# Rescheduling the background work around the S5 tail, the split-product U/V projections and the gMLP mixing

A Trainium2 kernel in Tile, reviewed for correctness before it was run.

## The reference

~~~python
import math
import jax, jax.numpy as jnp
from jax import lax
import numpy as np
D_MODEL = 1024
BATCH = 1
SEQ = 1024
DEPTH = 1
MEM_LEN = 256
EPS = 1e-6
GM_WIDTH = D_MODEL
GM_CHUNK = 128
GM_GROUP_CH = 128
GM_GROUPS = GM_WIDTH // GM_GROUP_CH
S5_WIDTH = D_MODEL // 2
S5_GROUP_CH = 16
S5_GROUPS = S5_WIDTH // S5_GROUP_CH
S5_STATE = 64
CA_HEADS = 4
CA_HEAD_DIM = D_MODEL // CA_HEADS
FFN_HIDDEN = ((8 * D_MODEL + 3 * 256 - 1) // (3 * 256)) * 256
IN_COLS = 2 * GM_WIDTH + S5_WIDTH + 2 * D_MODEL
SPLIT_POINTS = (2 * GM_WIDTH, 2 * GM_WIDTH + S5_WIDTH, 2 * GM_WIDTH + S5_WIDTH + D_MODEL)
kernel_name = 'hybrid_gmlp_s5_memxattn_block'
def rms_norm(x, g):
    xf = x.astype(jnp.float32)
    y = xf * lax.rsqrt(jnp.mean(xf * xf, axis=-1, keepdims=True) + EPS)
    return (y * g.astype(jnp.float32)).astype(x.dtype)
def layer_norm(x, g, b):
    xf = x.astype(jnp.float32)
    mu = jnp.mean(xf, axis=-1, keepdims=True)
    xc = xf - mu
    y = xc * lax.rsqrt(jnp.mean(xc * xc, axis=-1, keepdims=True) + EPS)
    return (y * g.astype(jnp.float32) + b.astype(jnp.float32)).astype(x.dtype)
def gmlp_branch(z, ln_g, ln_b, w_s, b_s):
    bsz, seq, _ = z.shape
    z = jax.nn.gelu(z)
    u, v = jnp.split(z, 2, axis=-1)
    v = layer_norm(v, ln_g, ln_b)
    v = v.reshape(bsz, seq // GM_CHUNK, GM_CHUNK, GM_GROUPS, GM_GROUP_CH)
    mask = jnp.tril(jnp.ones((GM_CHUNK, GM_CHUNK), dtype=bool))
    w = jnp.where(mask[None], w_s, jnp.zeros((), w_s.dtype))
    sv = jnp.einsum('gts,bnsgc->bntgc', w, v) + b_s.T[:, :, None]
    return u * sv.reshape(bsz, seq, GM_WIDTH)
def _ssm_combine(e1, e2):
    a1r, a1i, b1r, b1i = e1
    a2r, a2i, b2r, b2i = e2
    ar = a2r * a1r - a2i * a1i
    ai = a2r * a1i + a2i * a1r
    br = a2r * b1r - a2i * b1i + b2r
    bi = a2r * b1i + a2i * b1r + b2i
    return (ar, ai, br, bi)
def s5_branch(u, lam_re, lam_im, log_step, b_re, b_im, c_re, c_im, d, w_glu):
    f32 = jnp.float32
    dt = u.dtype
    bsz, seq, _ = u.shape
    uf = u.astype(f32).reshape(bsz, seq, S5_GROUPS, S5_GROUP_CH)
    lr = lam_re.astype(f32)
    li = lam_im.astype(f32)
    step = jnp.exp(log_step.astype(f32))[:, None]
    mag = jnp.exp(lr * step)
    ab_re = mag * jnp.cos(li * step)
    ab_im = mag * jnp.sin(li * step)
    den = lr * lr + li * li
    nr = ab_re - 1.0
    co_re = (nr * lr + ab_im * li) / den
    co_im = (ab_im * lr - nr * li) / den
    br_ = b_re.astype(f32)
    bi_ = b_im.astype(f32)
    bb_re = co_re[..., None] * br_ - co_im[..., None] * bi_
    bb_im = co_re[..., None] * bi_ + co_im[..., None] * br_
    bu_re = jnp.einsum('bsgh,gph->bsgp', uf, bb_re)
    bu_im = jnp.einsum('bsgh,gph->bsgp', uf, bb_im)
    a_re = jnp.broadcast_to(ab_re, (seq, S5_GROUPS, S5_STATE))
    a_im = jnp.broadcast_to(ab_im, (seq, S5_GROUPS, S5_STATE))
    def scan_one(br, bi):
        _, _, sr, si = lax.associative_scan(_ssm_combine, (a_re, a_im, br, bi), axis=0)
        return sr, si
    s_re, s_im = jax.vmap(scan_one)(bu_re, bu_im)
    y = (jnp.einsum('bsgp,ghp->bsgh', s_re, c_re.astype(f32))
         - jnp.einsum('bsgp,ghp->bsgh', s_im, c_im.astype(f32))
         + d.astype(f32) * uf)
    y = jax.nn.gelu(y.reshape(bsz, seq, S5_WIDTH))
    y = y * jax.nn.sigmoid(y @ w_glu.astype(f32))
    return y.astype(dt)
def cross_attention(h, mem_n, w_q, w_kv, w_o):
    bsz, seq, _ = h.shape
    q = (h @ w_q).reshape(bsz, seq, CA_HEADS, CA_HEAD_DIM)
    k, v = jnp.split(mem_n @ w_kv, 2, axis=-1)
    k = k.reshape(bsz, -1, CA_HEADS, CA_HEAD_DIM)
    v = v.reshape(bsz, -1, CA_HEADS, CA_HEAD_DIM)
    s = jnp.einsum('bshd,bmhd->bhsm', q, k).astype(jnp.float32) * (CA_HEAD_DIM ** -0.5)
    p = jax.nn.softmax(s, axis=-1).astype(h.dtype)
    o = jnp.einsum('bhsm,bmhd->bshd', p, v).reshape(bsz, seq, D_MODEL)
    return o @ w_o
def swiglu(h, w_gu, w_down):
    g, u = jnp.split(h @ w_gu, 2, axis=-1)
    return (jax.nn.silu(g) * u) @ w_down
def setup_inputs(seed: int = 0) -> dict:
    key = jax.random.key(seed)
    ks = jax.random.split(key, 32)
    L = DEPTH
    f32 = jnp.float32
    def nrm(k, shape, scale):
        return jax.random.normal(k, shape, f32) * scale
    def gain(k, shape):
        return 1.0 + 0.01 * jax.random.normal(k, shape, f32)
    lam_re = -0.5 * jnp.exp(0.05 * jax.random.normal(ks[8], (L, S5_GROUPS, S5_STATE), f32))
    lam_im = (math.pi * jnp.arange(S5_STATE, dtype=f32))[None, None, :] + 0.01 * jax.random.normal(ks[9], (L, S5_GROUPS, S5_STATE), f32)
    log_step = jax.random.uniform(ks[10], (L, S5_GROUPS), f32, math.log(1e-3), math.log(1e-1))
    return {
        'x': jax.random.normal(ks[0], (BATCH, SEQ, D_MODEL), f32),
        'mem': jax.random.normal(ks[1], (BATCH, MEM_LEN, D_MODEL), f32),
        'g_mix_pre': gain(ks[2], (L, D_MODEL)),
        'w_in': nrm(ks[3], (L, D_MODEL, IN_COLS), D_MODEL ** -0.5),
        'gm_ln_g': gain(ks[4], (L, GM_WIDTH)),
        'gm_ln_b': nrm(ks[5], (L, GM_WIDTH), 0.01),
        'gm_w_s': nrm(ks[6], (L, GM_GROUPS, GM_CHUNK, GM_CHUNK), GM_CHUNK ** -0.5),
        'gm_b_s': gain(ks[7], (L, GM_GROUPS, GM_CHUNK)),
        's5_lam_re': lam_re,
        's5_lam_im': lam_im,
        's5_log_step': log_step,
        's5_b_re': nrm(ks[11], (L, S5_GROUPS, S5_STATE, S5_GROUP_CH), (2 * S5_GROUP_CH) ** -0.5),
        's5_b_im': nrm(ks[12], (L, S5_GROUPS, S5_STATE, S5_GROUP_CH), (2 * S5_GROUP_CH) ** -0.5),
        's5_c_re': nrm(ks[13], (L, S5_GROUPS, S5_GROUP_CH, S5_STATE), (2 * S5_STATE) ** -0.5),
        's5_c_im': nrm(ks[14], (L, S5_GROUPS, S5_GROUP_CH, S5_STATE), (2 * S5_STATE) ** -0.5),
        's5_d': nrm(ks[15], (L, S5_GROUPS, S5_GROUP_CH), 1.0),
        's5_w_glu': nrm(ks[16], (L, S5_WIDTH, S5_WIDTH), S5_WIDTH ** -0.5),
        'w_br_gm': nrm(ks[17], (L, GM_WIDTH, D_MODEL), GM_WIDTH ** -0.5),
        'w_br_s5': nrm(ks[18], (L, S5_WIDTH, D_MODEL), S5_WIDTH ** -0.5),
        'w_mix_out': nrm(ks[19], (L, D_MODEL, D_MODEL), D_MODEL ** -0.5),
        'g_mix_post': gain(ks[20], (L, D_MODEL)),
        'g_ca_pre': gain(ks[21], (L, D_MODEL)),
        'g_mem': gain(ks[22], (L, D_MODEL)),
        'ca_w_q': nrm(ks[23], (L, D_MODEL, D_MODEL), D_MODEL ** -0.5),
        'ca_w_kv': nrm(ks[24], (L, D_MODEL, 2 * D_MODEL), D_MODEL ** -0.5),
        'ca_w_o': nrm(ks[25], (L, D_MODEL, D_MODEL), D_MODEL ** -0.5),
        'g_ca_post': gain(ks[26], (L, D_MODEL)),
        'g_ffn_pre': gain(ks[27], (L, D_MODEL)),
        'ffn_w_gu': nrm(ks[28], (L, D_MODEL, 2 * FFN_HIDDEN), D_MODEL ** -0.5),
        'ffn_w_down': nrm(ks[29], (L, FFN_HIDDEN, D_MODEL), FFN_HIDDEN ** -0.5),
        'g_ffn_post': gain(ks[30], (L, D_MODEL)),
    }
def reference(x, mem, g_mix_pre, w_in, gm_ln_g, gm_ln_b, gm_w_s, gm_b_s,
              s5_lam_re, s5_lam_im, s5_log_step, s5_b_re, s5_b_im, s5_c_re, s5_c_im,
              s5_d, s5_w_glu, w_br_gm, w_br_s5, w_mix_out, g_mix_post,
              g_ca_pre, g_mem, ca_w_q, ca_w_kv, ca_w_o, g_ca_post,
              g_ffn_pre, ffn_w_gu, ffn_w_down, g_ffn_post):
    for l in range(DEPTH):
        h = rms_norm(x, g_mix_pre[l])
        z = h @ w_in[l]
        z_gm, z_s5, z_ga, z_gb = jnp.split(z, SPLIT_POINTS, axis=-1)
        y_gm = gmlp_branch(z_gm, gm_ln_g[l], gm_ln_b[l], gm_w_s[l], gm_b_s[l])
        y_s5 = s5_branch(z_s5, s5_lam_re[l], s5_lam_im[l], s5_log_step[l],
                         s5_b_re[l], s5_b_im[l], s5_c_re[l], s5_c_im[l], s5_d[l], s5_w_glu[l])
        merged = (jax.nn.sigmoid(z_ga) * (y_gm @ w_br_gm[l])
                  + jax.nn.sigmoid(z_gb) * (y_s5 @ w_br_s5[l]))
        x = x + rms_norm(merged @ w_mix_out[l], g_mix_post[l])
        hc = rms_norm(x, g_ca_pre[l])
        mem_n = rms_norm(mem, g_mem[l])
        x = x + rms_norm(cross_attention(hc, mem_n, ca_w_q[l], ca_w_kv[l], ca_w_o[l]), g_ca_post[l])
        hf = rms_norm(x, g_ffn_pre[l])
        x = x + rms_norm(swiglu(hf, ffn_w_gu[l], ffn_w_down[l]), g_ffn_post[l])
    return x
_drawn_inputs = setup_inputs
def setup_inputs(seed=0):
    import zlib
    import numpy as np
    out = dict(_drawn_inputs(seed))
    spreads = {}
    factors = {'g_mix_pre': 5.482,
     'gm_ln_g': 8.0,
     'gm_ln_b': 8.0,
     'gm_b_s': 8.0,
     's5_lam_re': 200.0,
     's5_lam_im': 85.096,
     's5_log_step': 88.744,
     's5_b_re': 164.112,
     's5_b_im': 151.128,
     's5_c_re': 160.192,
     's5_c_im': 155.336,
     'g_mix_post': 7.378,
     'g_ca_pre': 8.0,
     'g_mem': 5.845,
     'g_ca_post': 200.0,
     'g_ffn_pre': 200.0,
     'g_ffn_post': 200.0}
    for name, (base, spread) in spreads.items():
        noise = np.random.default_rng([zlib.crc32(name.encode()), seed]).standard_normal(out[name].shape)
        drawn = base * np.exp(spread * noise) if base else spread * noise
        out[name] = __import__('jax').numpy.asarray(drawn.astype(out[name].dtype))
    for name, factor in factors.items():
        out[name] = (out[name] * factor).astype(out[name].dtype)
    return out
~~~

## The kernel before

This version passed the check below.

Parts that the change does not touch are left out, as marked.

~~~python
import math
from contextlib import ExitStack
import concourse.bass as bass
import concourse.tile as tile
from concourse import mybir
from concourse._compat import with_exitstack
from concourse.masks import make_identity
F = mybir.dt.float32
R = mybir.dt.float32r
BF = mybir.dt.bfloat16
I32 = mybir.dt.int32
AF = mybir.ActivationFunctionType
ALU = mybir.AluOpType
AX = mybir.AxisListType
P = 128
D = 1024
SEQ = 1024
MEM = 256
EPS = 1e-6
NG = 32
NST = 64
CH = 16
HID = 2816
NACT = 38
NWS = 8
NRAW = 3
LOOK = 3
NTAIL = 6
S5Y = (1, 1, 1, 2, 1, 1, 1, 2, 1, 1, 1, 1)
SIDES = ("A11", "S1", "S2", "S4", "A12", "S3", "A22")
MAGIC = 12582912.0
class Builder:
    def __init__(self, ctx, tc, ins):
        self.tc, self.nc, self.ins = tc, tc.nc, ins
        self.cp = ctx.enter_context(tc.tile_pool(name="cp", bufs=1))
        self.act = ctx.enter_context(tc.tile_pool(name="act", bufs=NACT))
        self.wr = ctx.enter_context(tc.tile_pool(name="wr", bufs=NRAW))
        self.ws = ctx.enter_context(tc.tile_pool(name="ws", bufs=NWS))
        self.pp = ctx.enter_context(tc.tile_pool(name="pp", bufs=8, space=bass.MemoryType.PSUM))
        self.dr = ctx.enter_context(tc.tile_pool(name="dr", bufs=1, space=bass.MemoryType.DRAM))
        self.jk = ctx.enter_context(tc.tile_pool(name="jk", bufs=2))
        self.stp = ctx.enter_context(tc.tile_pool(name="stp", bufs=8))
# ... lines 43 to 49 left out
    def slot(self, dt=F):
        return self.act.tile([P, 1024], dt, name="act", tag="act")
    def bank(self):
        return self.pp.tile([P, 512], F, name="ps", tag="ps")
    def bg(self, gen, delay=1):
        self.queue.append([self.now + delay, gen])
    def sub(self):
        self.now += 1
        for q in list(self.queue):
# ... lines 59 to 72 left out
    def load(self):
        while self.nd < self.bar and self.nd < self.nsp + NRAW:
            src, shape = self.plan[self.nd][1:]
            t = self.wr.tile([P, 1024], F, name="wr", tag="wr")
# ... lines 77 to 80 left out
    def split(self):
        self.load()
        t = self.raws.pop(self.nsp)
        hi = self.ws.tile([P, 1024], R, name="ws", tag="ws")
        lo = self.ws.tile([P, 1024], R, name="ws", tag="ws")
# ... lines 86 to 178 left out
    def s5_params_a(self):
# ... lines 180 to 190 left out
        self.dT = self.cp.tile([CH, NG], F, name="dT", tag="dT")
# ... lines 192 to 347 left out
    def s5_a(self, b):
        g = slice(4 * b, 4 * b + 4)
        S = self.s5s[b] = {}
# ... lines 351 to 466 left out
    def mm3(self, ps, a, b, first, last, more=False):
        self.mm(ps, a[0], b[0], first, False, more)
        self.mm(ps, a[0], b[1], False, False, more)
        self.mm(ps, a[1], b[0], False, last, more)
    def put(self, dst, src):
        self.nc.scalar.copy(dst[0], src)
        self.nc.vector.tensor_tensor(out=dst[1], in0=src, in1=dst[0].bitcast(F), op=ALU.subtract)
    def put_scaled(self, dst, src, col):
        self.nc.scalar.mul(dst[0], src, col)
        self.stt(dst[1], src, col, dst[0].bitcast(F), ALU.mult, ALU.subtract)
    def pair(self):
        return self.slot(R), self.slot(R)
    def tblock(self, ps, w, c, xs, n=8, every=2):
# ... lines 480 to 501 left out
    def newst(self):
        return self.stp.tile([P, 64], F, name="st", tag="st")
    def square(self, src, col, n=1024):
        j = self.jk.tile([P, 1024], BF, name="jk", tag="jk", bufs=1)
        self.nc.scalar.activation(out=j[:, 0:n], in_=src, func=AF.Square, accum_out=col)
    def bcast(self, src):
        t = self.slot()
        self.nc.sync.dma_start(t, src.partition_broadcast(P))
        return t
    def turn(self, xs, gi, dst, ks=range(8)):
        for k in ks:
            ps = self.bank()
            for t, x in enumerate(xs):
                self.nc.tensor.transpose(ps[:, t * 128:t * 128 + 128], x[:, k * 128:k * 128 + 128], self.ident)
            self.put_scaled(dst(k), ps[:, 0:128 * len(xs)], self.gc[:, gi * 8 + k:gi * 8 + k + 1])
            yield 1
    def halves(self):
        return [[None] * 4, [None] * 4]
    def hv(self, tt, half, k, new=False):
        if tt[half][k // 2] is None:
            assert new
            tt[half][k // 2] = self.pair()
        o = (k % 2) * 512
        return tuple(x[:, o:o + 512] for x in tt[half][k // 2])
    def consts(self):
        nc, i = self.nc, self.ins
        self.ident = self.cp.tile([P, P], F, name="ident", tag="ident")
        make_identity(nc, self.ident)
        g = self.cp.tile([32, P], F, name="grow", tag="grow")
        for j, n in enumerate(("g_mix_pre", "g_ca_pre", "g_ffn_pre", "g_mem")):
            nc.sync.dma_start(g[8 * j:8 * j + 8], i[n][0].rearrange("(k p) -> k p", p=P))
        self.gc = self.cp.tile([P, 32], F, name="gc", tag="gc")
        ps = self.bank()
        nc.tensor.transpose(ps[:, 0:32], g, self.ident[0:32, 0:32])
        nc.vector.tensor_copy(self.gc, ps[:, 0:32])
    def make_plan(self):
        i, pl = self.ins, self.plan
        T = lambda key, w, c, n=128: pl.append((key, w[:, c:c + n].rearrange("(k p) c -> p k c", p=P), (w.shape[0] // P, n)))
        N = lambda key, w, c, kp: pl.append((key, w[256 * kp:256 * kp + 256, c:c + 512].rearrange("(k p) c -> p k c", p=P), (2, 512)))
# ... lines 541 to 569 left out
    def start(self):
        nc, i = self.nc, self.ins
        mem, x = i["mem"][0], i["x"][0]
        self.kvd = self.dr.tile([4, P, 1024], F, name="kvd", tag="kvd")
# ... lines 574 to 587 left out
        self.ts(ms[1], ms[1], r[:, 1:2], ALU.mult)
        mt = [self.pair(), self.pair()]
        mv = lambda k: tuple(s[:, (k % 4) * 256:(k % 4) * 256 + 256] for s in mt[k // 4])
        for _ in self.turn(ms, 3, mv):
            pass
        ms = None
        self.hT = [self.pair() for _ in range(8)]
        hs = self.hs = lambda half: lambda k: tuple(s[:, half * 512:half * 512 + 512] for s in self.hT[k])
        def xgen():
            for half in range(2):
# ... lines 598 to 601 left out
                if not half:
                    lx(1)
                r = self.rms(st, 4)
                for t in range(4):
                    self.ts(xs[4 * half + t], xs[4 * half + t], r[:, t:t + 1], ALU.mult)
                yield 4
                yield from self.turn(xs[4 * half:4 * half + 4], 0, hs(half))
                for t in range(4):
                    xs[4 * half + t] = None
            self.xok = True
            self.s5_load()
            self.bg(self.s5_gen(), 5)
            self.bg(self.h_sums(), 2)
        self.bg(xgen())
        for c in range(2):
            ks = self.slot()
            for m in range(4 * c, 4 * c + 4):
                if m % 2 == 0:
                    ps = self.bank()
                w = self.get(("k", m))
                self.tblock(ps[:, (m % 2) * 256:(m % 2) * 256 + 256], w, 0, mv, every=4)
                self.rel()
                if m % 2:
                    nc.scalar.copy(ks[:, (m % 4 - 1) * 256:(m % 4 + 1) * 256], ps)
            nc.scalar.dma_start(self.kvd[c], ks)
        vs = [self.slot(), self.slot()]
        for cb in range(2):
            pss = [self.bank(), self.bank()]
            for kp in range(4):
                w = self.get(("kv", cb, kp))
                self.nblock(pss, w, 2 * kp, lambda k, t: tuple(s[:, t * 128:t * 128 + 128] for s in mv(k)), kp == 3)
                self.rel()
            for t in range(2):
                nc.scalar.copy(vs[t][:, cb * 512:cb * 512 + 512], pss[t])
        for t in range(2):
            nc.scalar.dma_start(self.kvd[2 + t], vs[t])
    def s5_gen(self):
        yield from self.s5_params_a()
        yield from self.s5_params_c()
        yield from self.s5_params_d()
        yield from self.s5_params_b()
        yield from self.s5_a(0)
        while not self.zok:
            yield 1
        yield 3
        yield from self.s5_b(0)
        yield from self.s5_a(1)
        for b in range(8):
            yield from self.s5_c(b)
            if b < 7:
                yield from self.s5_b(b + 1)
            else:
                yield 3
            yield from self.s5_d(b)
            if b < 6:
                yield from self.s5_a(b + 2)
        self.xx = self.yy = self.tz = self.rr = self.eR = self.eI = self.rp = self.eT = self.sp = self.pq = None
        self.m8 = self.al = self.be = self.zq = None
        self.yd = self.dr.tile([4, P, 1024], F, name="yd", tag="yd")
        for q in range(4):
            y = self.yq[q]
            self.nc.scalar.activation(out=y, in_=y, func=AF.Gelu_apprx_tanh)
        yield 1
        for q in range(4):
            self.nc.scalar.dma_start(self.yd[q], self.yq.pop(q))
        y = None
        yield from self.h_split()
    def h_sums(self):
        nc = self.nc
        A, S = ALU.add, ALU.subtract
        self.td = self.dr.tile([8, P, 1024], F, name="td", tag="td")
        for k in range(4):
            a, b = self.slot(), self.slot()
            for t, kk in ((a, k), (b, k + 4)):
                hi, lo = self.hT[kk]
                self.gt(t, hi.bitcast(F), lo.bitcast(F), A)
                yield 2
            (a0, a1), (b0, b1) = ((t[:, 0:512], t[:, 512:1024]) for t in (a, b))
            self.gt(a0, a1, a0, S)
# ... lines 681 to 686 left out
            yield 2
    def h_split(self):
        raw = {}
        at = {"T1": (0, 0), "T2": (1, 512), "T3": (0, 512), "T4": (1, 0)}
# ... lines 691 to 696 left out
        while todo:
# ... lines 698 to 702 left out
            for k in range(4):
                if n == "T2" and 2 * k not in raw:
                    ld(2 * k)
                if n == "T1":
                    if 2 * k not in raw:
                        ld(2 * k)
                    dst = tuple(x[:, 512:1024] for x in self.hT[k])
                else:
                    dst = self.fx(n, k, True)
                self.put(dst, raw[2 * k + j][:, o:o + 512])
                if n in ("T3", "T4"):
                    del raw[2 * k + j]
                yield 1
            self.sides.add(n)
    def hx(self, name, k):
        while name not in self.sides:
            self.sub()
        if name in ("11", "T1", "21", "22"):
            o = 0 if name in ("11", "21") else 512
            return tuple(x[:, o:o + 512] for x in self.hT[k + (4 if name[0] == "2" else 0)])
        return self.fx(name, k)
    def s5_in(self):
        self.zq = [self.slot() for _ in range(4)]
        while not self.xok:
            self.sub()
        ws = [self.get(("s5", kp)) for kp in range(2)]
        for half in range(2):
            pss = [self.bank() for _ in range(4)]
            for kp in range(4):
                if half == 0 and kp >= 2:
                    ws.append(self.get(("s5", kp)))
                self.nblock(pss, ws[kp], 2 * kp,
                            lambda k, t: tuple(s.rearrange("p (c j) -> p j c", j=8)[:, 4 * half + t] for s in self.hT[k]), kp == 3)
                if half:
                    self.rel()
            for t, ps in enumerate(pss):
                for q in range(4):
                    o = self.zq[q].rearrange("p (g j h) -> p g j h", g=8, j=8)[:, :, 4 * half + t]
                    self.nc.scalar.copy(o, ps[:, q * 128:q * 128 + 128].rearrange("p (g h) -> p g h", h=CH))
        self.zok = True
    def gates(self):
        nc = self.nc
        self.gd = {n: self.dr.tile([8, P, 1024], F, name=n + "d", tag=n + "d") for n in ("ga", "gb", "mb")}
# ... lines 746 to 757 left out
    def u_block(self, m):
        w = self.get(("u", m))
        u = self.slot()
        for half in range(2):
# ... lines 762 to 764 left out
            if half:
                self.rel()
        self.later(self.ud[m], u)
    def later(self, *new):
        while self.late:
            self.nc.scalar.dma_start(*self.late.pop(0))
        if new:
            self.late.append(new)
    def w_ops(self, gen):
        while self.nsp < self.bar:
            yield 1
        now = None
        while True:
            t = None
            if now is not None:
                while self.live >= NWS:
                    yield 1
                t = self.ws.tile([P, 1024], R, name="ws", tag="ws")
                self.live += 1
                self.nc.scalar.copy(t[:, 0:512], now)
            nxt = next(gen, ())
            if nxt:
                for x in nxt[1]:
                    self.gt(*x)
            if t is not None:
                self.tt(t[:, 512:1024], now, t[:, 0:512].bitcast(F), ALU.subtract)
                self.ops.append(t)
            if nxt == ():
                self.bar = len(self.plan)
                return
            now = nxt[0]
            yield 1
    def uv_sides(self):
        wi, h0, h1 = self.ins["w_in"][0], slice(0, 512), slice(512, 1024)
        A, S = ALU.add, ALU.subtract
        ld = self.nc.sync.dma_start
        def raw(m):
            g, u = self.wr.tile([P, 1024], F, name="wr", tag="wr"), self.slot()
            for t, c in ((g, m * 128), (u, m * 128 + 128)):
                ld(t.rearrange("p (k c) -> p k c", k=8), wi[:, c:c + 128].rearrange("(k p) c -> p k c", p=P))
            return g, u
        nxt, old = raw(2), None
        for m in (2, 4, 6):
            g, u = nxt
# ... lines 809 to 811 left out
            yield g[:, h1], ()
            if old is not None:
                yield old, ()
            yield d, ((d, u[:, h0], u[:, h1], A),)
            yield s, ((s, d, g[:, h0], S),)
            yield d, ((d, g[:, h1], s, S),)
            yield s, ((s, g[:, h0], u[:, h0], S),)
            old, g, u = u[:, h1], None, None
        d = s = None
        def row(j):
            t = self.wr.tile([P, 1024], F, name="wr", tag="wr") if j in (0, 1, 2) else self.slot()
            ld(t, wi[j * 128:j * 128 + 128, 1024:2048])
            return t
        r = {}
        for k in range(2):
            r[k] = row(k)
        yield old, ()
        old = None
        for k in (2, 3, 4, 5, 6, 7):
            r[k] = row(k)
        a, b = [r[k] for k in range(4)], [r[k + 4] for k in range(4)]
        r.clear()
        for k in range(4):
            yield a[k][:, h0], ()
        for k in range(4):
            d = self.tmp()
            yield d, ((d, a[k][:, h1], b[k][:, h1], A),)
        for k in range(4):
            yield a[k][:, h0], ((a[k][:, h1], a[k][:, h0], a[k][:, h1], S), (a[k][:, h0], b[k][:, h1], a[k][:, h1], S))
        for k in range(4):
            d = self.tmp()
            yield d, ((d, b[k][:, h0], a[k][:, h0], S),)
        for k in range(4):
            yield a[k][:, h1], ()
            a[k] = None
        d = None
        for k in range(4):
# ... lines 849 to 852 left out
    def take(self):
        while not self.ops:
            self.sub()
        return self.ops.pop(0)
    def u_pairs(self):
        nc = self.nc
        h0, h1 = slice(0, 512), slice(512, 1024)
        def prod(ps, name, first):
            xs = [self.hx(name, k) for k in range(4)]
            w = self.take()
            for k in range(4):
                self.mm3(ps, (w[:, k * 128:k * 128 + 128], w[:, 512 + k * 128:640 + k * 128]), xs[k],
                         first and k == 0, k == 3, not first)
                if k == 2:
                    self.sub()
            self.live -= 1
            self.sub()
        fin = None
        for m in (2, 4, 6):
            b, d, e = self.bank(), self.bank(), self.bank()
            u, v = self.slot(), self.slot()
            prod(b, "11", True)
            nc.scalar.copy(u[:, h0], b)
            prod(e, "21", True)
            self.tt(u[:, h0], e, u[:, h0], ALU.add)
            if fin:
                fin()
            prod(d, "T1", True)
            nc.scalar.copy(v[:, h1], d)
            prod(b, "T2", False)
            nc.scalar.copy(u[:, h1], b)
            prod(d, "22", False)
            self.tt(u[:, h1], d, u[:, h1], ALU.add)
            prod(b, "T3", False)
            self.tt(v[:, h1], b, v[:, h1], ALU.add)
            def fin(m=m, b=b, u=u, v=v):
                nc.scalar.activation(out=u, in_=u, func=AF.Gelu_apprx_tanh)
                self.later(self.ud[m], u)
                prod(b, "T4", False)
                nc.scalar.activation(out=v[:, h0], in_=b, func=AF.Gelu_apprx_tanh)
                nc.scalar.activation(out=v[:, h1], in_=v[:, h1], func=AF.Gelu_apprx_tanh)
                self.later(self.ud[m + 1], v)
            b = d = e = u = v = None
        fin()
        self.later()
    def s5_out(self):
        nc = self.nc
        while len(self.yT) < 4 or not self.yok:
            self.sub()
        yT, self.yT = self.yT, None
        ys = []
        for m in range(4):
            if m % 2 == 0:
                w = self.get(("glu", m // 2))
            y = self.pair()
            t = self.slot()
            for half in range(2):
                o = slice(half * 512, half * 512 + 512)
                ps = self.bank()
                self.tblock(ps, w, (m % 2) * 128, lambda k: tuple(s[:, o] for s in yT[k]), 4)
                nc.scalar.activation(out=t[:, o], in_=ps, func=AF.Sigmoid)
                f = tuple(s[:, o].bitcast(F) for s in yT[m])
                s2 = self.tmp()
                self.tt(s2, f[0], f[1], ALU.add)
                self.tt(t[:, o], t[:, o], s2, ALU.mult)
                self.put(tuple(s[:, o] for s in y), t[:, o])
            ys.append(y)
            if m % 2:
                self.rel()
        yT = None
        gb = {}
        def lg(m):
            gb[m] = self.slot()
            nc.sync.dma_start(gb[m], self.gd["gb"][m])
        lg(0)
        late = None
        for m in range(8):
            if m < 7:
                lg(m + 1)
            if m % 2 == 0:
                w = self.get(("bs", m // 2))
            g = gb.pop(m)
            for half in range(2):
                o = slice(half * 512, half * 512 + 512)
                ps = self.bank()
                self.tblock(ps, w, (m % 2) * 128, lambda k: tuple(s[:, o] for s in ys[k]), 4)
                self.tt(g[:, o], ps, g[:, o], ALU.mult)
            if m % 2:
                self.rel()
            if late:
                nc.scalar.dma_start(*late)
            late = self.gd["mb"][m], g
        nc.scalar.dma_start(*late)
    def tmp(self):
        return self.jk.tile([P, 512], F, name="tm", tag="tm", bufs=3)
    def y_turn(self):
        ys = []
        for q in range(4):
            ys.append(self.slot())
            self.nc.sync.dma_start(ys[q], self.yd[q])
        yield 2
        for q in range(4):
            self.yT.append(self.pair())
            for jh in range(2):
                ps = self.bank()
                for j in range(4):
                    o = (4 * jh + j) * 128
                    self.nc.tensor.transpose(ps[:, j * 128:j * 128 + 128], ys[q][:, o:o + 128], self.ident)
                dst = tuple(s.rearrange("p (c j) -> p j c", j=8)[:, 4 * jh:4 * jh + 4] for s in self.yT[q])
                self.put(dst, ps.rearrange("p (j c) -> p j c", j=4))
                yield 1
            ys[q] = None
        self.yok = True
    def v_phase(self):
        nc, i = self.nc, self.ins
        h0, h1 = slice(0, 512), slice(512, 1024)
        vt = self.vt = [None] * 8
        sums = [self.newst(), self.newst()]
        def ln(half):
            st = sums[half]
            mu = st[:, 40:44]
            self.tt(mu, st[:, 32:36], st[:, 36:40], ALU.add)
            self.ts(mu, mu, -1.0 / D, ALU.mult)
            for t in range(4):
                j = self.jk.tile([P, 1024], BF, name="jk", tag="jk", bufs=1)
                nc.scalar.activation(out=j, in_=vt[4 * half + t], func=AF.Square, bias=mu[:, t:t + 1],
                                     accum_out=st[:, t:t + 1])
                yield 1
            yield from self.rms_slow(st, 4)
            if half:
                self.lng = self.bcast(i["gm_ln_g"][0]), self.bcast(i["gm_ln_b"][0])
            lg, lb = self.lng
            for t in range(4):
                yield 1
                v = vt[4 * half + t]
                self.stt(v, v, st[:, 40 + t:41 + t], lg, ALU.add, ALU.mult)
                self.stt(v, v, st[:, 16 + t:17 + t], lb, ALU.mult, ALU.add)
            if not half:
                lg = lb = self.lng = None
                self.vok = True
        X, Y = ([self.bank() for _ in range(4)] for _ in range(2))
        def run(ps, name, first):
            for k in range(4):
                x = self.hx(name, k)
                w = self.take()
                for t in range(4):
                    c = slice(t * 128, t * 128 + 128)
                    self.mm3(ps[t], tuple(z[:, c] for z in x), (w[:, h0], w[:, h1]), first and k == 0, k == 3, not first)
                    if t % 2:
                        self.sub()
                self.live -= 1
                x = w = None
        st = lambda half, cb, t: sums[half][:, 32 + cb * 4 + t:33 + cb * 4 + t]
        gelu = lambda o, x, acc: nc.scalar.activation(out=o, in_=x, func=AF.Gelu_apprx_tanh, accum_out=acc)
        run(X, "11", True)
        for t in range(4):
            vt[t] = self.slot()
            nc.scalar.copy(vt[t][:, h0], X[t])
        run(Y, "T1", True)
        for k in range(4):
            self.hT[k] = None
        for t in range(4):
            vt[4 + t] = self.slot()
            nc.scalar.copy(vt[4 + t][:, h1], Y[t])
        run(X, "T2", False)
        del self.fxs["T2"]
        for t in range(4):
            nc.scalar.copy(vt[4 + t][:, h0], X[t])
        run(Y, "22", False)
        for t in range(4):
            v = vt[4 + t]
            self.tt(v[:, h0], Y[t], v[:, h0], ALU.add)
            gelu(v[:, h0], v[:, h0], st(1, 0, t))
        run(X, "T3", False)
        del self.fxs["T3"]
        for t in range(4):
            v = vt[4 + t]
            self.tt(v[:, h1], X[t], v[:, h1], ALU.add)
            gelu(v[:, h1], v[:, h1], st(1, 1, t))
        v = None
        self.bg(ln(1))
        run(Y, "21", True)
        for k in range(4, 8):
            self.hT[k] = None
        for t in range(4):
            self.tt(vt[t][:, h0], Y[t], vt[t][:, h0], ALU.add)
            gelu(vt[t][:, h0], vt[t][:, h0], st(0, 0, t))
        Y = None
        self.bg(self.y_turn(), 1)
        run(X, "T4", False)
        del self.fxs["T4"]
        self.hT = None
        for t in range(4):
            gelu(vt[t][:, h1], X[t], st(0, 1, t))
        X = None
        self.bg(ln(0))
        w = self.slot()
        nc.sync.dma_start(w.rearrange("p (g s) -> p g s", g=8), i["gm_w_s"][0].rearrange("g t s -> t g s"))
        nc.gpsimd.affine_select(out=w.rearrange("p (g s) -> p g s", g=8), in_=w.rearrange("p (g s) -> p g s", g=8),
                                pattern=[[0, 8], [-1, 128]], compare_op=ALU.is_ge, fill=0.0, base=0, channel_multiplier=1)
        self.wt = self.slot()
        def wturn():
            for h in range(2):
                ps = self.bank()
                for g in range(4):
                    o = (4 * h + g) * 128
                    nc.tensor.transpose(ps[:, g * 128:g * 128 + 128], w[:, o:o + 128], self.ident)
                nc.scalar.copy(self.wt[:, h * 512:h * 512 + 512], ps)
                yield 1
        self.bg(wturn(), 9)
        self.bg(self.gm_gen(), 10)
    def gm_gen(self):
        nc, i = self.nc, self.ins
        self.ygm = [None] * 8
        us = {}
        def lu(g):
            if g < 8:
                us[g] = self.slot()
                nc.sync.dma_start(us[g], self.ud[g])
        bs = self.bcast(i["gm_b_s"][0].rearrange("g t -> (g t)"))
        lu(0)
        while not self.vok:
            yield 1
        for g in range(8):
            y = self.pair()
            lu(g + 1)
            u = us.pop(g)
            for half in range(2):
                o = slice(half * 512, half * 512 + 512)
                ps = self.bank()
                for n in range(4):
                    self.mm(ps[:, n * 128:n * 128 + 128], self.vt[4 * half + n][:, g * 128:g * 128 + 128],
                            self.wt[:, g * 128:g * 128 + 128], True, True)
                t = self.tmp()
                self.tt(t.rearrange("p (n t) -> p n t", n=4), ps.rearrange("p (n t) -> p n t", n=4),
                        bs[:, g * 128:g * 128 + 128].unsqueeze(1).to_broadcast([P, 4, 128]), ALU.add)
                self.tt(u[:, o], t, u[:, o], ALU.mult)
                self.put(tuple(s[:, o] for s in y), u[:, o])
                yield 2
            self.ygm[g] = y
            u = y = t = ps = None
        self.vt = None
    def merge(self):
# ... lines 1096 to 1104 left out
        for m in range(8):
            if m < 7:
                lg(m + 1)
            w = self.get(("a", m))
            g, b = ld.pop(m)
            for half in range(2):
                o = slice(half * 512, half * 512 + 512)
                ps = self.bank()
                self.tblock(ps, w, 0, lambda k: tuple(s[:, o] for s in self.ygm[k]))
                self.tt(g[:, o], ps, g[:, o], ALU.mult)
                self.tt(g[:, o], g[:, o], b[:, o], ALU.add)
                self.put(self.hv(self.mg, half, m, True), g[:, o])
                if half:
                    self.rel()
        self.ygm = self.wt = None
    def proj(self, key, src, resid, gpost, spill, gi, sink=None):
        nc = self.nc
        gB = self.bcast(gpost)
        dst = self.halves()
        def chain(half, st, os_, xr):
            self.tt(st[:, 0:4], st[:, 40:44], st[:, 44:48], ALU.add)
# ... lines 1126 to 1147 left out
            else:
                yield from self.turn(os_, gi, lambda k: self.hv(dst, half, k, True))
        for half in range(2):
            st = self.newst()
# ... lines 1152 to 1157 left out
            for cb in range(2):
                if sink and half and cb:
                    self.bg(self.f_preps())
                pss = [self.bank() for _ in range(4)]
                for kp in range(4):
                    w = self.get((key, half, cb, kp))
                    self.nblock(pss, w, 2 * kp, lambda k, t: tuple(s[:, t * 128:t * 128 + 128] for s in self.hv(src, half, k)), kp == 3)
                    self.rel()
                for t, ps in enumerate(pss):
                    self.square(ps, st[:, 40 + 4 * cb + t:41 + 4 * cb + t], 512)
                    nc.vector.tensor_copy(os_[t][:, cb * 512:cb * 512 + 512], ps)
            src[half] = None
            self.bg(chain(half, st, os_, xr))
        return dst
    def attention(self, hc):
        nc = self.nc
        kvs = [self.pair() for _ in range(4)]
        def lkv():
            for n in range(4):
                t = self.slot()
                nc.sync.dma_start(t, self.kvd[n])
                yield 6
                self.put(kvs[n], t)
        self.bg(lkv(), 12)
        kT = lambda h, dc: tuple(s[:, ((2 * h + dc) % 4) * 256:((2 * h + dc) % 4) * 256 + 256] for s in kvs[h // 2])
        vv = lambda mc, c: tuple(s[:, c * 128:c * 128 + 128] for s in kvs[2 + mc])
        q, o = self.halves(), self.halves()
        def qblock(half, m):
            w = self.get(("q", half, m))
            ps = self.bank()
            self.tblock(ps, w, 0, lambda k: self.hv(hc, half, k))
            self.put(self.hv(q, half, m, True), ps)
            self.rel()
        def head(half, h):
# ... lines 1192 to 1281 left out
    def f_raw(self, kind, m):
# ... lines 1283 to 1285 left out
        g, u = self.wr.tile([P, 1024], F, name="wr", tag="wr"), None
# ... lines 1287 to 1291 left out
    def f_sides(self):
        raw = self.f_raw(*self.todo[0])
        old = None
        for j, (kind, m) in enumerate(self.todo):
# ... lines 1296 to 1306 left out
            S = ALU.subtract
# ... lines 1308 to 1323 left out
    def f_preps(self):
# ... lines 1325 to 1327 left out
        while True:
            t = None
            if now is not None:
                while self.live >= NWS:
                    yield 1
                t = self.ws.tile([P, 1024], R, name="ws", tag="ws")
# ... lines 1334 to 1346 left out
    def ffn(self, out):
# ... lines 1348 to 1350 left out
        actd = self.dr.tile([7 * np_, P, 512], F, name="actd", tag="actd")
# ... lines 1352 to 1394 left out
        def block(kind, m, prev):
# ... lines 1396 to 1425 left out
            silu(z0)
            def fin():
                prod(b, "T4", False, end)
                if kind != "all":
# ... lines 1430 to 1468 left out
    def d_prep(self, actd, ops):
# ... lines 1470 to 1475 left out
        A, S = ALU.add, ALU.subtract
# ... lines 1477 to 1485 left out
        def la(s):
            t = self.wr.tile([P, 1024], F, name="wr", tag="wr")
# ... lines 1488 to 1507 left out
        for s in range(n):
# ... lines 1509 to 1516 left out
            else:
                t, w = (self.ws.tile([P, 1024], R, name="ws", tag="ws") for _ in range(2))
# ... lines 1519 to 1540 left out
    def down(self, ops, out):
# ... lines 1542 to 1544 left out
        A = ALU.add
        X, Y = ([self.bank() for _ in range(4)] for _ in range(2))
        xr = [None] * 8
        def take():
            while not ops:
                self.sub()
            return ops.pop(0)
        def mm(ps, op, t, first, last, more):
            a, w = op
            self.mm3(ps, (a[:, t * 128:t * 128 + 128], a[:, 512 + t * 128:640 + t * 128]), (w[:, h[0]], w[:, h[1]]), first, last, more)
        def run(ps, first, n=np_, then=None):
            for k in range(n):
                op = take()
                for t in range(4):
# ... lines 1559 to 1561 left out
                    if t % 2:
                        self.sub()
                self.live -= 2
                op = None
        def quarters():
            s = self.slot(), self.slot()
            return [s[t // 2][:, h[t % 2]] for t in range(4)]
        def each(*fs, wait=1):
            for t in range(4):
# ... lines 1571 to 1593 left out
        p1 = quarters()
        self.bg(each(lambda t: nc.scalar.copy(p1[t], X[t])))
        run(Y, True)
        p5 = quarters()
        self.bg(each(lambda t: nc.scalar.copy(p5[t], Y[t])))
        run(X, False)
        u2 = quarters()
        self.bg(each(lambda t: nc.scalar.copy(u2[t], X[t])))
        os_ = [self.slot() for _ in range(4)]
        run(Y, False, then=lambda t: nc.scalar.copy(os_[t][:, h[1]], Y[t]))
        self.bg(each(lambda t: self.tt(os_[t][:, h[1]], os_[t][:, h[1]], u2[t], A)))
        gB = self.bcast(self.ins["g_ffn_post"][0])
        lx(range(4))
        run(Y, True)
        u2 = None
        self.bg(finish(os_, self.newst()))
        os_ = None
        u3 = quarters()
        run(X, False, then=lambda t: nc.scalar.copy(u3[t], X[t]))
        st = self.newst()
        def mid():
# ... lines 1615 to 1617 left out
            yield from each(lambda t: self.tt(p5[t], p5[t], gB[:, h[1]], ALU.mult))
        self.bg(mid())
        p1 = None
        run(X, False, np_ - NTAIL)
# ... lines 1622 to 1624 left out
        for t in range(4):
            for j, op in enumerate(tail):
                mm(X[t], op, t, False, j == NTAIL - 1, True)
                if j % 2:
                    self.sub()
                if j == 1 and pend:
                    pend()
# ... lines 1632 to 1649 left out
    def go(self, out):
        i = self.ins
        self.make_plan()
        self.s5s, self.yq, self.zok, self.xok, self.vok, self.yok, self.plain = {}, {}, False, False, False, False, False
        self.fxs, self.ops, self.late, self.yT, self.sides = {}, [], [], [], {"11", "21", "22"}
        self.ud = self.dr.tile([8, P, 1024], F, name="ud", tag="ud")
        self.x1d = self.dr.tile([8, P, 1024], F, name="x1d", tag="x1d")
        self.x2d = self.dr.tile([8, P, 1024], F, name="x2d", tag="x2d")
        self.start()
        self.s5_in()
        self.gates()
        self.bg(self.w_ops(self.uv_sides()), 1)
        for m in range(2):
            self.u_block(m)
        self.plain = True
        self.u_pairs()
        self.v_phase()
        self.s5_out()
        self.merge()
        xr = i["x"][0].rearrange("(t p) c -> t p c", p=P)
        hc = self.proj("w_mix_out", self.mg, xr, i["g_mix_post"][0], self.x1d, 1)
        self.mg = None
        o = self.attention(hc)
        self.fxs, self.ff = {}, [None, None]
        self.ops, self.oz = [], {}
        nm = HID // P
        ms = [m for m in range(nm) if m % 4 != 2]
        self.todo = [("first", m) for m in ms] + [("rest" if m in ms else "all", m) for m in range(nm)]
        self.pd = self.dr.tile([nm, P, 1024], F, name="pd", tag="pd")
# ... lines 1679 to 1685 left out
_INS = ['x', 'mem', 'g_mix_pre', 'w_in', 'gm_ln_g', 'gm_ln_b', 'gm_w_s', 'gm_b_s',
# ... lines 1687 to 1690 left out
_OUTS = [((1, 1024, 1024), 'float32')]
def kernel(**inputs):
# ... lines 1693 to 1699 left out
    for name in _INS:
        a = _np.ascontiguousarray(inputs[name])
        arrays[f"in_{name}_dram"] = a
        args.append(nc.dram_tensor(f"in_{name}_dram", a.shape, _mybir.dt.from_np(a.dtype), kind="ExternalInput").ap())
    for i, (shape, dtype) in enumerate(_OUTS):
        dt = _mybir.dt.from_np(_np.dtype(dtype))
        args.append(nc.dram_tensor(f"out_{i}_dram", shape, dt, kind="ExternalOutput").ap())
    with _tile.TileContext(nc) as tc:
        block_kernel(tc, *args)
    r = _run(nc, [arrays], core_ids=[0])
    got = tuple(r.results[0][f"out_{i}_dram"] for i in range(len(_OUTS)))
    return got[0]
~~~

## The change

The change removes PE and ScalarE stalls between the S5 scan, the U/V projections and the gMLP branch by moving background work. The S5 output is now transposed at the end of `s5_gen` and stored already turned, so `y_split` only reloads it and splits it into high and low parts, needs no PSUM bank, and can start earlier. The last U product (`fin`) is deferred past the first V run, with `uv_sides` reordered to match. `gm_gen` moves into `s5_out`, the layer-norm gains are fetched sooner, and `h_sums` starts after the S5 parameters.

~~~diff
--- before.py
+++ after.py
@@ -610,9 +610,8 @@
                     xs[4 * half + t] = None
             self.xok = True
             self.s5_load()
             self.bg(self.s5_gen(), 5)
-            self.bg(self.h_sums(), 2)
         self.bg(xgen())
         for c in range(2):
             ks = self.slot()
             for m in range(4 * c, 4 * c + 4):
@@ -639,8 +638,9 @@
         yield from self.s5_params_a()
         yield from self.s5_params_c()
         yield from self.s5_params_d()
         yield from self.s5_params_b()
+        self.bg(self.h_sums(), 4)
         yield from self.s5_a(0)
         while not self.zok:
             yield 1
         yield 3
@@ -660,13 +660,27 @@
         self.yd = self.dr.tile([4, P, 1024], F, name="yd", tag="yd")
         for q in range(4):
             y = self.yq[q]
             self.nc.scalar.activation(out=y, in_=y, func=AF.Gelu_apprx_tanh)
+        self.bg(self.h_split(), 1)
+        yield 2
+        late = None
+        for q in range(4):
+            y, t = self.yq.pop(q), self.slot()
+            for jh in range(2):
+                ps = self.bank()
+                for j in range(4):
+                    o = (4 * jh + j) * 128
+                    self.nc.tensor.transpose(ps[:, j * 128:j * 128 + 128], y[:, o:o + 128], self.ident)
+                self.nc.scalar.copy(t.rearrange("p (c j) -> p j c", j=8)[:, 4 * jh:4 * jh + 4],
+                                    ps.rearrange("p (j c) -> p j c", j=4))
+                yield 1
+            if late:
+                self.nc.scalar.dma_start(*late)
+            late = self.yd[q], t
+            y = t = None
         yield 1
-        for q in range(4):
-            self.nc.scalar.dma_start(self.yd[q], self.yq.pop(q))
-        y = None
-        yield from self.h_split()
+        self.nc.scalar.dma_start(*late)
     def h_sums(self):
         nc = self.nc
         A, S = ALU.add, ALU.subtract
         self.td = self.dr.tile([8, P, 1024], F, name="td", tag="td")
@@ -824,16 +838,16 @@
             return t
         r = {}
         for k in range(2):
             r[k] = row(k)
-        yield old, ()
-        old = None
         for k in (2, 3, 4, 5, 6, 7):
             r[k] = row(k)
         a, b = [r[k] for k in range(4)], [r[k + 4] for k in range(4)]
         r.clear()
         for k in range(4):
             yield a[k][:, h0], ()
+        yield old, ()
+        old = None
         for k in range(4):
             d = self.tmp()
             yield d, ((d, a[k][:, h1], b[k][:, h1], A),)
         for k in range(4):
@@ -892,10 +906,9 @@
                 nc.scalar.activation(out=v[:, h0], in_=b, func=AF.Gelu_apprx_tanh)
                 nc.scalar.activation(out=v[:, h1], in_=v[:, h1], func=AF.Gelu_apprx_tanh)
                 self.later(self.ud[m + 1], v)
             b = d = e = u = v = None
-        fin()
-        self.later()
+        return fin
     def s5_out(self):
         nc = self.nc
         while len(self.yT) < 4 or not self.yok:
             self.sub()
@@ -919,8 +932,12 @@
             ys.append(y)
             if m % 2:
                 self.rel()
         yT = None
+        gm = self.gm_gen()
+        for _ in range(4):
+            next(gm)
+        self.bg(gm, 2)
         gb = {}
         def lg(m):
             gb[m] = self.slot()
             nc.sync.dma_start(gb[m], self.gd["gb"][m])
@@ -944,27 +961,23 @@
             late = self.gd["mb"][m], g
         nc.scalar.dma_start(*late)
     def tmp(self):
         return self.jk.tile([P, 512], F, name="tm", tag="tm", bufs=3)
-    def y_turn(self):
+    def y_split(self):
         ys = []
         for q in range(4):
             ys.append(self.slot())
             self.nc.sync.dma_start(ys[q], self.yd[q])
-        yield 2
+        yield 3
         for q in range(4):
-            self.yT.append(self.pair())
-            for jh in range(2):
-                ps = self.bank()
-                for j in range(4):
-                    o = (4 * jh + j) * 128
-                    self.nc.tensor.transpose(ps[:, j * 128:j * 128 + 128], ys[q][:, o:o + 128], self.ident)
-                dst = tuple(s.rearrange("p (c j) -> p j c", j=8)[:, 4 * jh:4 * jh + 4] for s in self.yT[q])
-                self.put(dst, ps.rearrange("p (j c) -> p j c", j=4))
+            y = self.pair()
+            for h in (slice(0, 512), slice(512, 1024)):
+                self.put(tuple(x[:, h] for x in y), ys[q][:, h])
                 yield 1
             ys[q] = None
+            self.yT.append(y)
         self.yok = True
-    def v_phase(self):
+    def v_phase(self, fin):
         nc, i = self.nc, self.ins
         h0, h1 = slice(0, 512), slice(512, 1024)
         vt = self.vt = [None] * 8
         sums = [self.newst(), self.newst()]
@@ -978,10 +991,8 @@
                 nc.scalar.activation(out=j, in_=vt[4 * half + t], func=AF.Square, bias=mu[:, t:t + 1],
                                      accum_out=st[:, t:t + 1])
                 yield 1
             yield from self.rms_slow(st, 4)
-            if half:
-                self.lng = self.bcast(i["gm_ln_g"][0]), self.bcast(i["gm_ln_b"][0])
             lg, lb = self.lng
             for t in range(4):
                 yield 1
                 v = vt[4 * half + t]
@@ -1004,8 +1015,11 @@
                 x = w = None
         st = lambda half, cb, t: sums[half][:, 32 + cb * 4 + t:33 + cb * 4 + t]
         gelu = lambda o, x, acc: nc.scalar.activation(out=o, in_=x, func=AF.Gelu_apprx_tanh, accum_out=acc)
         run(X, "11", True)
+        fin()
+        self.later()
+        fin = None
         for t in range(4):
             vt[t] = self.slot()
             nc.scalar.copy(vt[t][:, h0], X[t])
         run(Y, "T1", True)
@@ -1022,24 +1036,25 @@
         for t in range(4):
             v = vt[4 + t]
             self.tt(v[:, h0], Y[t], v[:, h0], ALU.add)
             gelu(v[:, h0], v[:, h0], st(1, 0, t))
+        self.lng = self.bcast(i["gm_ln_g"][0]), self.bcast(i["gm_ln_b"][0])
         run(X, "T3", False)
         del self.fxs["T3"]
         for t in range(4):
             v = vt[4 + t]
             self.tt(v[:, h1], X[t], v[:, h1], ALU.add)
             gelu(v[:, h1], v[:, h1], st(1, 1, t))
         v = None
         self.bg(ln(1))
+        self.bg(self.y_split(), 2)
         run(Y, "21", True)
         for k in range(4, 8):
             self.hT[k] = None
         for t in range(4):
             self.tt(vt[t][:, h0], Y[t], vt[t][:, h0], ALU.add)
             gelu(vt[t][:, h0], vt[t][:, h0], st(0, 0, t))
         Y = None
-        self.bg(self.y_turn(), 1)
         run(X, "T4", False)
         del self.fxs["T4"]
         self.hT = None
         for t in range(4):
@@ -1059,9 +1074,8 @@
                     nc.tensor.transpose(ps[:, g * 128:g * 128 + 128], w[:, o:o + 128], self.ident)
                 nc.scalar.copy(self.wt[:, h * 512:h * 512 + 512], ps)
                 yield 1
         self.bg(wturn(), 9)
-        self.bg(self.gm_gen(), 10)
     def gm_gen(self):
         nc, i = self.nc, self.ins
         self.ygm = [None] * 8
         us = {}
@@ -1071,9 +1085,9 @@
                 nc.sync.dma_start(us[g], self.ud[g])
         bs = self.bcast(i["gm_b_s"][0].rearrange("g t -> (g t)"))
         lu(0)
         while not self.vok:
-            yield 1
+            self.sub()
         for g in range(8):
             y = self.pair()
             lu(g + 1)
             u = us.pop(g)
@@ -1661,10 +1675,9 @@
         self.bg(self.w_ops(self.uv_sides()), 1)
         for m in range(2):
             self.u_block(m)
         self.plain = True
-        self.u_pairs()
-        self.v_phase()
+        self.v_phase(self.u_pairs())
         self.s5_out()
         self.merge()
         xr = i["x"][0].rearrange("(t p) c -> t p c", p=P)
         hc = self.proj("w_mix_out", self.mg, xr, i["g_mix_post"][0], self.x1d, 1)
~~~

## The check

The check is the build for the chip, then a run in the instruction-level simulator with its race detector on. The run must end, and the outputs must be finite and agree with the reference within bounds. The ways it can end:

A. it passes
B. a data race: two accesses to the same memory (SBUF, PSUM or DRAM) that nothing orders, a PSUM bank conflict among them
C. a semaphore race: a wait that different increments can meet, or an increment or clear that is not ordered with a wait and can change what the wait sees
D. deadlock or hang: instructions wait on each other for ever, whether the build finds the cycle, the simulator stops, or the run times out
E. NaN or inf turns up in an output or on the way
F. wrong values: finite, but they differ from the reference by more than the check allows
G. a read of memory that was never written or still holds another tile's data, or an access out of bounds
H. the build refuses the kernel: no space, an operand or instruction that the hardware rules do not allow, or a check of the builder such as low-precision accumulation
I. the chip stops the program with an error

## The review, before the run

**Operand order between `w_ops` and its consumers.** `take()` pops blindly, so a mismatch would give wrong values.
- `uv_sides` now yields four `a[k][:, h0]`, then `old`, then the four `d`.
- `v_phase` takes four in `run(X, "11", True)`, one in `fin()` (T4 of m=6), then four for T1. The orders agree.
- Nothing writes `old` (`u[:, h1]`) in between. `a[k][:, h0]` is overwritten only in the later T2 yields.

**PSUM banks (8).**
- `X, Y` are created while `fin` still holds `b`, so nine tiles are named. Slots come at first write.
- During `run(X, "11")` the open banks are X (4) and `b` (1). Y's first write comes after `fin()` has read `b`, so `b`'s release does not depend on Y. The maximum is 8.
- While X and Y hold all eight, no background generator may need a bank. `w_ops`, `ln` and `y_split` use none; the old `y_turn` did. `wturn` comes after `X = None`.
- The new transposes in `s5_gen` use banks and take about 11 `sub` steps. `h_split` needs at least 16, and `u_pairs` needs all its sides at m=2, so the tail has ended before `v_phase`.
- `b` keeps its accumulation across the X run. Per the Trainium skill's PSUM page, a starting matmul clears written-bits only in its own bank, and X lies in other banks.

**`yd`.** `late` stores q0 after q1, q1 after q2, q2 after q3, and q3 at the end: four stores. `y_split` is queued after T3 in `v_phase`, long after them, and Tile orders the DRAM tile. The layout is the old one: the same `o`, the same `"p (c j) -> p j c"` view, and both `jh` halves fill `t`. The extra fp32 copy loses nothing.

**Act slots (38).**
- *U, m=6, rows loaded early:* hT 16, fx about 12, rows 5, `old` 1, u/v of m=4 2, u6 1, and v2 awaiting its store. That is 38, and v2's store waits on nothing new.
- *First V copies:* hT 16, fx 12, rows 5, vt 4 = 37. u6, v6 and `old` drain independently.
- *`y_split`:* hT 8, fx 4, vt 8, rows about 4, gains 2, ys plus yT at most 9 = 35.
- *`s5_out` at g=7:* ygm 16, vt 8, ys 8, wt, bs, u7, gb up to 3 = 38. The `late` store there does not read `y`, but ScalarE issues it after the copy into `y`, so one tile more could lock.
- *`s5_gen` tail beside `h_split`:* yq and `t` add about four. Their stores read nothing of `h_split`.

**`gm_gen`.**
- `self.sub()` inside the generator runs only in the first foreground `next(gm)`, before `bg(gm, 2)`. It therefore cannot re-enter itself.
- `self.wt` must be traced before the first matmul. `wturn` finishes at step 10; eight `tblock` calls in the GLU part give about 16 steps, and `vok` also has to be set.
- `merge` needs all `ygm`. Twelve halves remain, so the generator ends at step 26; the second loop gives about 32.
- ud[6] and ud[7] are stored by `fin()` and `self.later()` before any `lu`.

**`h_sums` later.** It must store `td` before `h_split` loads it. It needs 32 steps, while eight S5 blocks stand between. It reads `hT` before T1 overwrites it.

**`lng`.** It is set before T3. `ln(1)` reads it before `ln(0)`, queued later, drops it.

**`wr` ring.** g of m=6 has its last read before rows 0 to 2 are written, so three slots suffice.

**dtypes and engines.** `put` from an fp32 SBUF tile is already used in `lkv`. No DMA casts, and GpSimd touches no PSUM. The arithmetic is unchanged.

The least trusted place is the act-slot count, in `s5_out` with `gm_gen` beside the `bs` loop and in the S5 tail beside `h_split`, because some bodies are left out.

Chances: A 86%, B 1%, C 1%, D 7%, E 1%, F 2%, G 1%, H 1%, I 0%.
Forecast: A.

## The result

The version passed the check. It also gave the right result on a Trainium2 chip.

## Which parts matter

Each of these was run through the same check:

- the change without its part at lines 614 to 643 (from `self.bg(self.h_sums(), 2)`) of the kernel before: passed the check
- the change without its part at lines 664 to 836 (from `yield 1`) of the kernel before: gave wrong values ("output 0 (1, 1024, 1024): relative error 1.203e+00 (under 2e-2 is asked for); farthest at (0, 7, 300): -662.83349609375 for 1196.427734375")

## Why

The second ablated run gives the sharpest evidence. With the part at lines 664 to 836 left out, the kernel gave wrong values, with a relative error of 1.203e+00. That part holds two producer changes: the transposes at the end of `s5_gen`, and the moved `yield old, ()` in `uv_sides`. Their consumers had stayed in the new form.

**Operand order.** `take()` does `return self.ops.pop(0)` and checks no name. The new producer yields four `a[k][:, h0]`, then `old`, then four `d`. The new consumer pops four in `run(X, "11", True)`, one in `fin()` for T4 of m=6, then four for T1. With the old producer, `run(X, "11", True)` takes `old`, a0, a1 and a2, and `fin()` takes a3. Both orders use five operands, so the streams line up again at T1. Nothing hangs, and the values are wrong.

**The layout of `yd`.** `y_split` splits what it loads without turning it. This is right because the tail of `s5_gen` now transposes and writes through `t.rearrange("p (c j) -> p j c", j=8)`, the same view and the same `o` as the old `y_turn`. With the old tail, unturned tiles reach the GLU products. Either mismatch explains wrong values on paper. The run left both out together, so it does not say how much each contributed.

**All of `yd` is stored.** The stores trail by one: `late = self.yd[q], t` is issued after the next `q`, and the last by the closing `self.nc.scalar.dma_start(*late)`. That makes four stores. Without the last line, q3 would be read unwritten (not run).

**PSUM banks.** X, Y and `b` make nine tiles for eight slots. In code order the first writes of X come first, then the last product and reads of `b` in `fin()`, then `fin = None`, then the first write of Y. Y's first write can therefore wait for the release of `b`, and that release does not wait for Y. Calling `fin()` after the T1 run would put the waiter before the holder's last use: Y's fourth tile would wait for `b`, whose last product on the PE and last read on ScalarE come later in the code; whether the scheduler could still place them first is open (not run).

**Banks of background work.** X and Y then hold all eight. `y_split` uses no bank, which is what lets it be queued before `run(Y, "21", True)`. The tail of `s5_gen` does use banks. It yields 2, eight times 1, then 1, which is 11 steps. `h_split`, queued beside it, yields at least 16 times before all four sides exist, and `u_pairs` needs all of them.

**`gm_gen`.** The `self.sub()` inside it runs only during the foreground `next(gm)` calls, before `self.bg(gm, 2)`, so the queue cannot re-enter it. Its reads of `ud[6]` and `ud[7]` follow `self.later()` in `v_phase`. It reads `self.wt` after the GLU products, by which time `wturn` (delay 9, two steps) has been traced.

**`h_sums`.** With the part at lines 614 to 643 left out, the check passed. The old start therefore works with the rest of the change, and the move is not what keeps the result right. Both starts finish with `hT` before `h_split` overwrites it.

**Not settled.** The exact peak of `act` slots is open, since some bodies are left out above; the pass shows only that the 38 slots never locked. No timing is shown, so any gain in speed is open.

## On a chip

The Trainium skill's PSUM page says that a bank collision ends the run with an error status, and that a clash of written-bits gives wrong numbers and no error. The check looks for the first as a data race, and can find the second by comparing the outputs with the reference. Here the version also gave the right result on a Trainium2 chip, which closes the question for that run. Speed and other inputs rest on nothing shown.

## The review in hindsight

The forecast was right. One step that the runs bear on was matching the yield order of `uv_sides` against the blind pops: four, one, four. The review said that a mismatch there "would give wrong values", and the run without that part, which also restored the old `yd` tail, ended in exactly that class.

The `yd` layout check, comparing `o` and the `"p (c j) -> p j c"` view with the old `y_turn`, was the other half of the same run. The bank argument held too.

The weak part is the `act` tally. It uses "about" for several terms and still lands on 38 exactly, so the sums do not carry it. The 7% for a deadlock reflected that fairly.

The review treated the later start of `h_sums` as something to close by step counts. The run without that move passed, so both starts pass the check.

## What to carry to other kernels

When a change moves a consumer along a queue that is popped without names, write both orders side by side. A shifted order with equal totals can realign, and the failure can then be wrong values and not a hang. When work such as a transpose moves across a DRAM store, check that producer and reader changed together: the run with the producer side restored, the old operand order with it, gave wrong values. When a generator that uses PSUM banks moves, list which foreground tiles hold banks at every step where it can run.
